# A change to a kernel

A Trainium2 kernel in Tile. Each change is traced through the code before it is run; then its result is given, and at the end why.

## The inputs

From the reference program:

~~~python
D_MODEL = 2048
BATCH = 1
SEQ = 256
DEPTH = 2
DEC_BATCH = 8
DEC_SEQ = 4
PAST_LEN = 2048
PAGE_SIZE = 128
N_MIXERS = 2
N_POOL_LAYERS = (DEPTH + 1) // 2
N_RET_LAYERS = DEPTH // 2
POOL_WINDOWS = (2, 4, 8, 16)
POOL_GROUPS = len(POOL_WINDOWS)
POOL_GW = D_MODEL // POOL_GROUPS
POOL_BUF = max(POOL_WINDOWS) - 1
RET_HEADS = 8
RET_DK = D_MODEL // RET_HEADS
RET_DV = 2 * RET_DK
RET_QK = RET_HEADS * RET_DK
RET_V = RET_HEADS * RET_DV
RET_CHUNK = 128
ROPE_BASE = 10000.0
FFN_DIM = 5632
CONV_W = 3
PLE_DIM = 256
EPS = 1e-6
kernel_name = "hybrid_pool_retention_decoder_step"
F32 = jnp.float32
_drawn_inputs = setup_inputs
def setup_inputs(seed: int = 0) -> dict:
    key = jax.random.key(seed)
    ks = jax.random.split(key, 24)
    nrm = jax.random.normal
    F2 = 2 * FFN_DIM
    return {
        "x_prompt": nrm(ks[0], (BATCH, SEQ, D_MODEL), F32),
        "x_sample": nrm(ks[1], (DEC_BATCH, DEC_SEQ, D_MODEL), F32),
        "p_prompt": nrm(ks[2], (DEPTH, BATCH, SEQ, PLE_DIM), F32),
        "p_sample": nrm(ks[3], (DEPTH, DEC_BATCH, DEC_SEQ, PLE_DIM), F32),
        "state_pool": nrm(ks[4], (N_POOL_LAYERS, DEC_BATCH, POOL_BUF, D_MODEL), F32),
        "state_ret": 0.1 * nrm(ks[5], (N_RET_LAYERS, DEC_BATCH, RET_HEADS, RET_DK, RET_DV), F32),
        "state_conv": nrm(ks[6], (DEPTH, DEC_BATCH, CONV_W - 1, F2), F32),
        "norm_mix": 1.0 + 0.02 * nrm(ks[7], (DEPTH, D_MODEL), F32),
        "norm_ffn": 1.0 + 0.02 * nrm(ks[8], (DEPTH, D_MODEL), F32),
        "norm_ple": 1.0 + 0.02 * nrm(ks[9], (DEPTH, D_MODEL), F32),
        "norm_final": 1.0 + 0.02 * nrm(ks[10], (D_MODEL,), F32),
        "pool_w": nrm(ks[11], (N_POOL_LAYERS, POOL_GROUPS, POOL_GW, POOL_GW), F32) * POOL_GW ** -0.5,
        "pool_scale": 0.5 + 0.05 * nrm(ks[12], (N_POOL_LAYERS, D_MODEL), F32),
        "ret_w_in": nrm(ks[13], (N_RET_LAYERS, D_MODEL, 2 * RET_QK + 2 * RET_V), F32) * D_MODEL ** -0.5,
        "ret_w_out": nrm(ks[14], (N_RET_LAYERS, RET_V, D_MODEL), F32) * RET_V ** -0.5,
        "ffn_w_up": nrm(ks[15], (DEPTH, D_MODEL, F2), F32) * D_MODEL ** -0.5,
        "ffn_conv_w": 0.5 * nrm(ks[16], (DEPTH, CONV_W, F2), F32),
        "ffn_conv_b": 0.01 * nrm(ks[17], (DEPTH, F2), F32),
        "ffn_w_down": nrm(ks[18], (DEPTH, FFN_DIM, D_MODEL), F32) * FFN_DIM ** -0.5,
        "ple_w_proj": nrm(ks[19], (DEPTH, PLE_DIM, D_MODEL), F32) * PLE_DIM ** -0.5,
        "ple_w_gate": nrm(ks[20], (DEPTH, D_MODEL, D_MODEL), F32) * D_MODEL ** -0.5,
    }
def setup_inputs(seed=0):
    import zlib
    import numpy as np
    out = dict(_drawn_inputs(seed))
    spreads = {}
    factors = {'norm_ple': 27.82, 'norm_final': 8.196, 'ffn_conv_b': 6.863}
    for name, (base, spread) in spreads.items():
        noise = np.random.default_rng([zlib.crc32(name.encode()), seed]).standard_normal(out[name].shape)
        drawn = base * np.exp(spread * noise) if base else spread * noise
        out[name] = __import__('jax').numpy.asarray(drawn.astype(out[name].dtype))
    for name, factor in factors.items():
        out[name] = (out[name] * factor).astype(out[name].dtype)
    return out
~~~

## The kernel

This version passes the check below. Parts that the changes do not touch are left out, as marked.

~~~python
from collections import deque
from contextlib import ExitStack
import numpy as np
import concourse.bass as bass
import concourse.tile as tile
from concourse import mybir
from concourse._compat import with_exitstack
F32 = mybir.dt.float32
F32R = mybir.dt.float32r
I32 = mybir.dt.int32
AF = mybir.ActivationFunctionType
ALU = mybir.AluOpType
MUL, ADD, SUB = ALU.mult, ALU.add, ALU.subtract
D = 2048
# ... lines 15 to 17 left out
NT = NP + NS
# ... lines 19 to 22 left out
DV = 512
# ... lines 24 to 28 left out
S_BUFS = 8
# ... lines 30 to 34 left out
PIECE = 1500.0
# ... lines 36 to 38 left out
def _constants():
# ... lines 40 to 44 left out
    for w, win in enumerate(WINDOWS):
# ... lines 46 to 50 left out
        for b in range(8):
            for t in range(4):
                n = 4 * b + t
                for j in range(t - win + 1, t + 1):
                    if j >= 0:
                        pc[4 * b + j, w, n] += 1 / win
                    elif w < 3:
# ... lines 58 to 97 left out
        self.pre, self.after, self.done = pre, after, done
# ... lines 99 to 101 left out
def trunk_kernel(ctx: ExitStack, tc: tile.TileContext, I: dict, O: dict):
    nc = tc.nc
    V, A, T, SP, GP = nc.vector, nc.scalar, nc.tensor, nc.sync, nc.gpsimd
# ... lines 105 to 108 left out
    free = deque(banks)
    kept = [0]
    def sbank():
        return free.popleft()
    def release(b):
        free.append(b)
# ... lines 115 to 117 left out
    x = cst.tile([128, KT, NT], F32, name="x")
    xh = cst.tile([128, KT, NT], F32R, name="xh")
    xl = cst.tile([128, KT, NT], F32R, name="xl")
    rb = cst.tile([128, NT], F32, name="rb")
    rtok = cst.tile([128, 3], F32, name="rtok")
    ssq = cst.tile([128, 3], F32, name="ssq")
    acc = cst.tile([128, NT], F32, name="acc")
# ... lines 125 to 130 stand in the diff
    class Op:
        __slots__ = ("eng", "cost", "fn", "nb", "key", "dep", "end", "late")
        def __init__(self, eng, cost, fn, nb=0, key=None, dep=(), late=0.0):
            self.eng, self.cost, self.fn, self.nb, self.key, self.dep, self.end = eng, cost, fn, nb, key, dep, 0.0
            self.late = late
    def charge(e, cost, at=0.0):
        t = clk[e] = max(clk[e], at) + cost
        return t
    def ov(n, fn, **kw):
        return Op("V", (n + 66) / 0.96, fn, **kw)
    def oa(n, fn, ptr=0, **kw):
        return Op("A", n / 1.2 + 93 * (1 + ptr), fn, **kw)
    def op_(cost, fn, **kw):
        return Op("P", cost, fn, **kw)
    def wait(n):
        return Op("W", n, None)
    def note(k):
        return Op("N", 0, lambda: ready.add(k))
    def chained(c):
        for a, b in zip(c, c[1:]):
            b.dep = (a,)
        return c
    def skew(chains):
# ... lines 154 to 156 left out
        for t in range(len(chains) + max(len(c) for c in chains) - 1):
            for i, c in enumerate(chains):
                if 0 <= t - i < len(c):
                    out.append(c[t - i])
        return out
    def fits(q):
        op = q[0]
        return op.nb <= len(free) - kept[0] and (op.key is None or op.key in ready)
    def inputs(op):
        return max((d.end for d in op.dep), default=0.0) + LAT + op.late
    def run(q):
        op = q.popleft()
        if op.eng in clk:
            op.end = charge(op.eng, op.cost, max(inputs(op), clk["P"] if op.eng != "P" else 0.0))
        if op.fn:
            op.fn()
    def timely(op):
        if op.eng == "N":
            return True
        if op.eng == "P":
            return inputs(op) <= clk["P"]
        return inputs(op) <= clk["P"] + SLACK and clk[op.eng] <= clk["P"] + SLACK
    def drain(q):
        if q and q[0].eng == "W":
            q[0].cost -= 1
            if q[0].cost > 0:
                return
            q.popleft()
        pe = 0
        while q and q[0].eng != "W" and fits(q) and timely(q[0]) and pe < 900:
            if q[0].eng == "P":
                pe += q[0].cost
            run(q)
# ... lines 190 to 200 stand in the diff
        while not cond():
            step()
    def force_key(k):
        force(lambda: k in ready)
    def flush():
        while main or side:
            step()
# ... lines 208 to 216 left out
    def rms_r():
        V.tensor_scalar(ssq, ssq, 1.0 / D, EPS, MUL, ADD)
# ... lines 219 to 225 left out
    def split_hl(hi, lo, src):
        A.copy(hi, src)
        V.tensor_tensor(lo, src, hi.bitcast(F32), SUB)
    def ssq_ops(M):
        if M == 0:
            return [oa(NT, lambda: A.activation(acc, x[:, M], AF.Square))]
# ... lines 232 to 235 left out
        return chained([oa(NT, square), ov(NT, lambda: V.tensor_tensor(acc, acc, sq[0], ADD))])
    def xg_ops(M, ph):
# ... lines 238 to 241 left out
        return chained([oa(NT, lambda: A.activation(xh[:, M], x[:, M], AF.Copy, scale=g), 1), ov(NT, low)])
    def norm_ops(ph, dep=()):
# ... lines 244 to 263 left out
        def keep():
            A.copy(rb, c[0][:, :NT])
            release(c[0])
            ready.add(("rb", ph))
        first = [op_(500, ssum, nb=1, dep=dep), Op("V", 2200, root)]
        if ph == PH_FINAL:
            return chained(first)
        return chained(first + [Op("V", 500, spread), op_(900, bcast, nb=1), oa(NT, keep)])
    lag = []
    def finalize(M, ph):
        a, b = ssq_ops(M), xg_ops(M, ph)
        main.extend([a[0], b[0]])
        main.extend(lag)
        lag[:] = [b[1]] + a[1:]
        if M == 15:
            main.extend(lag)
            last = tuple(lag)
            lag.clear()
            main.extend(norm_ops(ph, last))
# ... lines 283 to 293 left out
        st = ExitStack()
        phase_stack[0] = st
        return st.enter_context(tc.tile_pool(name=name, bufs=1))
    class PoolPhase:
        def loads(self):
            p = self.p = new_pool("poolp")
            t = lambda n, s: p.tile(s, F32, name=n)
            xp = I["x_prompt"][0]
            self.x0, self.x1, self.x4 = t("x0", [128, D]), t("x1", [128, D]), t("x4", [128, 512])
            self.sb, self.sbb = t("sb", [128, D]), t("sbb", [120, 512])
            self.pq, self.pc = t("pq", [128, 4, 272]), t("pc", [128, 6, 32])
            self.prow, self.gbc, self.sqs = t("prow", [128, 128]), t("gbc", [32, D]), t("sqs", [128, D // 2])
            self.sel, self.rsel = t("sel", [128, 2, 128]), t("rsel", [128, 2])
            self.xe, self.ge, self.g4 = t("xe", [120, 256]), t("ge", [120, 256]), t("g4", [128, 512])
            g0 = I["norm_mix"][0]
            x4 = I["x_sample"].rearrange("b t (c f) -> c (b t) f", c=4)
            for i, t in enumerate((self.x0, self.x1)):
                for h in range(2):
                    c = slice(h * (D // 2), (h + 1) * (D // 2))
                    if i == h == 1:
                        for j in range(4):
                            SP.dma_start(self.x4[32 * j:32 * j + 32], x4[j])
                        SP.dma_start(self.pc, I["pc"])
                    SP.dma_start(t[:, c], xp[128 * i:128 * i + 128, c])
                    if i == h == 0:
                        SP.dma_start(ident, I["ident"])
            for a, r in (("norm_mix", 0), ("norm_ffn", 32), ("norm_ple", 64)):
                GP.dma_start(self.prow[r:r + 32], I[a].rearrange("l (k c) -> (l k) c", c=128))
            GP.dma_start(self.prow[96:112], I["norm_final"].rearrange("(k c) -> k c", c=128))
            GP.dma_start(self.prow[112:128], I["pool_scale"].rearrange("l (k c) -> (l k) c", c=128))
            SP.dma_start(self.pq[:, 0], I["pq"][:, 0])
            SP.dma_start(self.sb[0:32], I["x_sample"].rearrange("b t d -> (b t) d"))
            SP.dma_start(self.gbc, g0.partition_broadcast(32))
            SP.dma_start(self.sb[32:88, 0:512], I["state_pool"][0, :, 8:15, 0:512])
            SP.dma_start(self.pq[:, 1], I["pq"][:, 1])
            SP.dma_start(self.sb[32:88, 512:2048], I["state_pool"][0, :, 8:15, 512:2048])
            for i in range(2):
                dma(i)
            SP.dma_start(self.pq[:, 2:4], I["pq"][:, 2:4])
            SP.dma_start(self.sbb, I["state_pool"][0, :, :, 1536:2048])
            for i in range(2, RAW_BUFS):
                dma(i)
            SP.dma_start(self.sel, I["sel"])
            SP.dma_start(self.xe, xp[241:256].rearrange("t (e c) -> (t e) c", e=8))
            for t in range(15):
                SP.dma_start(self.ge[8 * t:8 * t + 8], g0.rearrange("(e c) -> e c", e=8))
            for j in range(4):
                SP.dma_start(self.g4[32 * j:32 * j + 32], g0[512 * j:512 * j + 512].partition_broadcast(32))
        def start(self):
            V.memset(ones, 1.0)
            V.memset(ssq, 1.0)
            for i in range(4):
                if i == 3:
                    A.activation(self.sqs[:, 0:512], self.x4, AF.Square, accum_out=tiny[:, 8:9])
                t = (self.x0, self.x1)[i // 2][:, (i % 2) * (D // 2):(i % 2 + 1) * (D // 2)]
                A.activation(self.sqs[:, 0:D // 2], t, AF.Square, accum_out=tiny[:, 9 + i:10 + i])
# ... lines 350 to 373 left out
            clk["P"] = clk["A"] = clk["V"] = 13500.0
# ... lines 375 to 382 left out
            ops = skew(chains + self.quad(1))
            for n, op in enumerate(ops):
# ... lines 385 to 391 left out
        def direct(self, ops):
            for n, op in enumerate(ops):
                q = deque([op])
                run(q)
                if op.eng == "P" and n >= 4:
# ... lines 397 to 408 left out
        def weigh(self, gi):
            w = self.pq[:, gi]
            self.rdy = [
                oa(144, lambda: A.activation(w[:, 0:144], w[:, 0:144], AF.Copy, scale=rtok[:, 0:1]), 1),
                ov(128, lambda: V.tensor_scalar(w[:, 144:272], w[:, 144:272], rtok[:, 1:2], None, MUL))]
            return list(self.rdy)
        def sbg(self, gi):
            c = slice(512 * gi, 512 * gi + 512)
            return [ov(512, lambda: V.tensor_tensor(self.sb[0:32, c], self.sb[0:32, c], self.gbc[0:32, c], MUL))]
        def quad(self, gi):
            chains = []
            for M in range(4 * gi, 4 * gi + 4):
# ... lines 421 to 442 left out
                chains.append([op_(700 if gi < 3 else 850, prod, nb=1), Op("A", 480, high), Op("V", 440, low)])
                chains[-1][0].dep = tuple(self.rdy)
            return chains
        def last(self):
# ... lines 447 to 457 left out
            def out():
# ... lines 459 to 461 left out
                GP.dma_start(O["pool_s"][0, :, 0:11, :], I["state_pool"][0, :, 4:15, :])
                ready.add("rows")
            main.extend(chained([op_(250, factors, nb=1), Op("V", 150, keep), Op("V", 900, rows)]) + [Op("N", 0, out)])
        def build(self):
            for gi in range(4):
# ... lines 467 to 480 left out
                groups.append(Group(
                    4, wparts(I["pool_w"][0, gi], 0, 0),
                    lambda k, gi=gi: xmov(4 * gi + k),
                    lambda k, gi=gi, need=need: need(4 * gi + k), evac, pre, None, done))
    class FfnPhase:
        def __init__(self, l, ph, nxt):
            self.l, self.ph, self.nxt = l, ph, nxt
        def start(self):
            force(lambda: not side and "rows" in ready)
# ... lines 490 to 500 left out
            for s in range(3):
                SP.dma_start(cst_[:, s], I["ffn_conv_w"][l, s].rearrange("(m c) -> m c", c=128))
            SP.dma_start(cst_[:, 3], I["ffn_conv_b"][l].rearrange("(m c) -> m c", c=128))
            src = I["state_conv"][l].rearrange("b s (j k c) -> (b s) j k c", k=8, c=128)
# ... lines 505 to 523 left out
            side.append(wait(24))
            side.extend(skew([[op_(350, conv_t, nb=1), oa(352, conv_c)]] + [
                [op_(450, lambda j0=j0, j1=j1: state_t(j0, j1), nb=1),
                 oa(512, lambda j0=j0, j1=j1: state_c(j0, j1))] for j0, j1 in ((0, 4), (4, 8), (8, 11))]))
            side.append(note(("conv", l)))
# ... lines 529 to 539 left out
        def up_done(self, q, up, n):
            U, cv, l = self.U, self.cv, self.l
            s0 = 4 * (n % 2)
            mt0 = 4 * q + (FT if up else 0)
# ... lines 544 to 546 left out
            main.append(oa(64, lambda: A.copy(
                uv[:, :, :, 0:2], self.sc[:, mt0:mt0 + 4].rearrange("p q (b t) -> p q b t", t=2))))
            def chain(i):
# ... lines 550 to 553 left out
                def c0():
                    c[0] = self.p.tile([128, 306], F32, tag="cu" if up else "cg", name="c", bufs=4)
                    if not up:
# ... lines 557 to 570 left out
                def lo():
                    V.tensor_tensor(self.hl[:, hs], hf[0], self.hh[:, hs].bitcast(F32), SUB)
                    ready.add(("h", l, 4 * q + i))
                ops = [oa(304, c0, 2), ov(304, lambda: c1(1)), ov(304, lambda: c1(0))]
                if not up:
                    return ops + [oa(304, gate)]
                return ops + [ov(360, prod), oa(NT, lambda: A.copy(self.hh[:, hs], hf[0])), ov(NT, lo)]
            main.extend(skew([chain(i) for i in range(4)]))
            main.append(oa(64, lambda: A.copy(
                self.uls[:, mt0:mt0 + 4].rearrange("p q (b t) -> p q b t", t=2), uv[:, :, :, 4:6])))
            main.append(oa(8, lambda: A.copy(
                self.ulp[:, :, mt0:mt0 + 4].rearrange("p t q -> p q t"), U[:, s0:s0 + 4, 256:258])))
            main.append(note(("u", l, n)))
            if up and q == 10:
                main.append(Op("N", 0, self.tail_state))
        def tail_state(self):
# ... lines 587 to 605 left out
            def pc():
                up = self.p.tile([88, 2, 128], F32, name="ulpt")
                A.copy(up, c["p"][:88, 0:256].rearrange("p (s c) -> p s c", s=2))
                release(c["p"])
                for s in range(2):
                    GP.dma_start(O["conv_p"][l, 0, s].rearrange("(m c) -> m c", c=128), up[:, s])
            side.append(wait(2))
            side.extend(skew([[op_(450, lambda j0=j0, j1=j1: st(j0, j1), nb=1),
                               oa(512, lambda j0=j0, j1=j1: sc(j0, j1))]
                              for j0, j1 in ((0, 4), (4, 8), (8, 11))] + [[op_(250, pt, nb=1), oa(256, pc)]]))
        def build(self):
            l = self.l
            wu, wd = I["ffn_w_up"][l], I["ffn_w_down"][l]
# ... lines 619 to 621 left out
            def up_quad(q, up):
# ... lines 623 to 625 left out
                groups.append(Group(
                    KT, wparts(wu, 0, 512 * q + (FFN if up else 0)), xmov, xneed(self.ph),
                    lambda m, ps: self.up_evac(m, ps, n), pre, None,
                    lambda: self.up_done(q, up, n)))
            quads = [range(max(0, 2 * c - 1), 2 * c + 1) for c in range(6)]
            def down(c):
                kt = range(4 * quads[c][0], 4 * quads[c][-1] + 4)
                for mq in range(4):
# ... lines 634 to 638 left out
                    groups.append(Group(
# ... lines 640 to 649 left out
    class PlePhase:
        def __init__(self, l, ph, nxt):
            self.l, self.ph, self.nxt = l, ph, nxt
        def start(self):
            force(lambda: not side and ("u", self.l, 21) in ready)
# ... lines 655 to 658 left out
            SP.dma_start(pt, I["p_prompt"][l, 0].rearrange("(k p) c -> p k c", p=128))
            SP.dma_start(pts, I["p_sample"][l].rearrange("b t c -> (b t) c"))
# ... lines 661 to 672 left out
            side.append(wait(18))
            side.extend(skew([[op_(300, lambda k=k: tr(k), nb=1),
                               oa(NT, lambda k=k: A.copy(self.ph_[:, k], c[k][:, :NT])),
                               ov(NT, lambda k=k: lo(k))] for k in range(2)]))
            side.append(note(("p", l)))
            if self.nxt == PH_FINAL:
                self.sq = p.tile([128, 4, NT], F32, name="sqf")
                self.yt = p.tile([128, 2, D], F32, name="yt")
                self.ys = p.tile([32, D], F32, name="ys")
        def build(self):
            l, nxt = self.l, self.nxt
            wg, we = I["ple_w_gate"][l], I["ple_w_proj"][l]
            def fin_ops(M):
# ... lines 686 to 702 left out
                return chained([oa(NT, scale, 1), op_(330, tr, nb=1), oa(450, keep)])
            def finish():
# ... lines 705 to 709 left out
                for m in range(4):
                    M = 12 + m
                    fx.append(self.p.tile([128, NT], F32, tag="fx", name="fx", bufs=4))
# ... lines 713 to 720 left out
                for m in range(4):
                    ps = sbank()
                    tp.append(ps)
# ... lines 724 to 732 left out
            def fin_out():
                yp = O["y_p"][0]
                for k in range(2):
                    for h in range(2):
# ... lines 737 to 741 left out
                        SP.dma_start(yp[128 * k:128 * k + 128, c], self.yt[:, k, c])
                V.tensor_scalar(self.ys, self.ys, rtok[:32, 2:3], None, MUL)
                SP.dma_start(O["y_s"].rearrange("b t d -> (b t) d"), self.ys)
            for mq in range(4):
# ... lines 746 to 752 left out
                def eev(m, ps, mq=mq):
# ... lines 754 to 761 left out
                    main.append(ov(NT, lambda: V.tensor_tensor(x[:, M], x[:, M], sg[:, m], ADD)))
                    if M == 15:
                        main.append(note("x15"))
                    a = ssq_ops(M)
                    b = xg_ops(M, nxt) if mq == 3 else []
                    main.append(a[0])
                    main.extend(b[:1])
                    main.extend(lag)
                    lag[:] = a[1:] + b[1:]
                    if M == 15:
                        main.extend(lag)
                        last = (a[-1],)
                        lag.clear()
                        main.extend(norm_ops(nxt, last))
                def edone(mq=mq):
# ... lines 777 to 782 left out
                    main.extend(skew([ssq_ops(M) for M in quad]))
                    main.extend(skew([fin_ops(M) for M in quad]))
                def after(j, mq=mq):
                    if mq == 3 and nxt != PH_FINAL and j < 6:
                        a, b = xg_ops(2 * j, nxt), xg_ops(2 * j + 1, nxt)
                        main.extend([a[0], b[0], a[1], b[1]])
                groups.append(Group(KT, wparts(wg, 0, 512 * mq), xmov, xneed(self.ph), gev,
                                    self.start if mq == 0 else None, after))
                groups.append(Group(2, wparts(we, 0, 512 * mq),
                                    lambda k: (self.ph_[:, k], self.pl_[:, k]),
                                    lambda k: force_key(("p", l)), eev, done=edone))
    class RetPhase:
        def rope(self):
            V.tensor_tensor(self.cos, self.cos, rb, MUL)
            V.tensor_tensor(self.sin, self.sin, rb, MUL)
            ready.add("rope")
        def start(self):
            force(lambda: not side and "x15" in ready)
# ... lines 801 to 803 left out
            main.append(Op("V", 700, self.rope, key=("rb", PH_RET)))
            SP.dma_start(self.cos, I["cos"])
            SP.dma_start(self.sin, I["sin"])
            self.kd = t("kd", [128, HEADS, 2])
            self.bm = t("bm", [128, 4])
            GP.dma_start(self.kd, I["kd"])
            GP.dma_start(self.bm, I["bm"])
# ... lines 811 to 816 stand in the diff
            self.qk = t("qk", [128, 2, 2, NT])
            self.sh, self.sl = t("sch", [128, 384], F32R), t("scl", [128, 384], F32R)
            self.vh, self.vl = t("vth", [128, 2, DV], F32R), t("vtl", [128, 2, DV], F32R)
            self.kh, self.kl = t("kth", [128, 2, DK], F32R), t("ktl", [128, 2, DK], F32R)
            self.sg = t("rsg", [128, 4, NT])
            self.kdf = t("kdf", [128, 2, 32])
            self.qsf = t("qsf", [128, 2, 32])
            self.ksr = t("ksr", [128, DK])
            self.vsf = t("vsf", [128, 4, 32])
            self.vst = t("vst", [128, DV], F32R)
# ... lines 827 to 830 left out
            self.on2 = t("on2", [128, DV])
# ... lines 832 to 834 left out
            self.nb = t("nb", [128, 3])
            self.vv = t("vv", [128, 3])
        def tl(self, tag, shape, bufs, dt=F32):
            return self.p.tile(shape, dt, tag=tag, name=tag, bufs=bufs)
# ... lines 839 to 842 left out
        def qk_done(self, h):
# ... lines 844 to 847 left out
            self.hd = self.tl("hd", [128, 352], 1)
            SP.dma_start(self.hd, I["hd"][h])
            fm = self.fm
            f = fm.rearrange("p (a b) n -> p a b n", b=2)
            def mul(i):
                if i == 0:
                    self.t2 = self.tl("t2", [128, 4 * NT], 1).rearrange("p (a n) -> p a n", a=4)
# ... lines 855 to 858 left out
            def add(i):
                s = self.t2.rearrange("p (a b) n -> p a b n", b=2)
                if i == 0:
                    V.tensor_tensor(self.qk[:, :, 0], f[:, :, 0], s[:, :, 1], SUB)
                else:
                    V.tensor_tensor(self.qk[:, :, 1], f[:, :, 1], s[:, :, 0], ADD)
                    ready.add(("fmq", h))
            for i in range(2):
                main.append(Op("V", 1340, lambda i=i: mul(i)))
            self.rot = [Op("V", 670, lambda i=i: add(i)) for i in range(2)]
            main.extend(self.rot)
            main.append(Op("N", 0, lambda: self.attention(h)))
        def v_evac(self, m, ps, h):
# ... lines 872 to 875 left out
            if m == 3:
                ready.add(("v", h))
        def g_evac(self, m, ps, h):
# ... lines 879 to 881 left out
            def sil():
                A.activation(self.sg[:, m], self.sg[:, m], AF.Silu)
                if m == 3:
                    ready.add(("g", h))
            main.append(oa(NT, sil))
        def attention(self, h):
            g = GAMMA[h]
            q, k = self.qk[:, 0], self.qk[:, 1]
            qs, ks = q[:, :, 256:288], k[:, :, 256:288]
            st = {}
            dm, gx, sk, ds = (self.hd[:, a:b] for a, b in ((0, 256), (256, 288), (288, 320), (320, 352)))
# ... lines 893 to 908 stand in the diff
                st["kr"] = self.tl("kr", [128, 2, 32], 1, F32R)
                A.copy(st["kr"], self.kdf)
            oct_ = lambda t: t.rearrange("p a (r t) -> p (a r) t", t=8)
            kr = lambda: oct_(st["kr"].bitcast(F32))
            kdf = oct_(self.kdf)
            ops, o = [], {}
            def add(name, op, deps=""):
                op.dep = op.dep + tuple(o[d] for d in deps.split())
                o[name] = op
# ... lines 918 to 924 stand in the diff
            krp = stk[:, 256:512].rearrange("p (k r c t) -> p k r c t", k=2, r=4, c=4)
            vsk = stk.rearrange("p (a c t) -> p a c t", c=4, t=8)
            def krep():
                for kk in range(2):
                    A.copy(krp[:, kk], pairs(ks[:, kk]).unsqueeze(2).broadcast_to([128, 4, 4, 8]))
            add("krp", Op("A", 400, krep), "rot")
            add("qsf", ov(64, lambda: V.tensor_tensor(self.qsf, qs, bc(gx), MUL)))
            add("kdf", ov(64, lambda: V.tensor_tensor(self.kdf, ks, bc(sk), MUL)))
# ... lines 933 to 938 left out
            def mask():
                ps = st["sc"]
                f = st["sf"] = self.tl("t2", [128, 4 * NT], 1)[:, 0:384]
# ... lines 942 to 958 left out
            add("sc", op_(1300, scores, nb=1), "rot")
            add("qh0", oa(32, lambda: A.copy(qv[0][:, :, 0:4], qsrc[0])), "qsf")
            add("qh1", oa(32, lambda: A.copy(qv[1][:, :, 0:4], qsrc[1])))
            add("kr", oa(64, kr_), "kdf")
            add("ktr", op_(430, ktrans, nb=1))
            add("ql0", ov(32, lambda: V.tensor_tensor(qv[0][:, :, 32:36], qsrc[0], qv[0][:, :, 0:4].bitcast(F32), SUB)), "qh0")
            add("ql1", ov(32, lambda: V.tensor_tensor(qv[1][:, :, 32:36], qsrc[1], qv[1][:, :, 0:4].bitcast(F32), SUB)), "qh1")
            add("kst0", oa(128, lambda: A.copy(kst[:, :, 0:2], kr().unsqueeze(2).broadcast_to([128, 8, 2, 8]))), "kr")
            add("kst2", ov(64, lambda: V.tensor_tensor(kst[:, :, 2], kdf, kr(), SUB)), "kr")
            add("kst3", ov(64, lambda: V.tensor_tensor(kst[:, :, 3], kdf, kr(), SUB)))
            add("mask", Op("V", 560, mask), "sc")
            add("kd0", oa(256, lambda: kdec(0), 1), "ktr")
            add("kd1", oa(256, lambda: kdec(1), 1))
            add("mh", oa(384, lambda: A.copy(self.sh, st["sf"])), "mask")
            add("kl0", ov(256, lambda: kdecl(0)), "kd0")
            add("kl1", ov(256, lambda: kdecl(1)), "kd1")
            add("ml", ov(384, lambda: V.tensor_tensor(self.sl, st["sf"], self.sh.bitcast(F32), SUB)), "mh")
# ... lines 976 to 984 left out
                V.tensor_tensor(self.ssf, st["st"][:, 256:288], ds, MUL)
                release(st["st"])
            add("stk", op_(1100, stacks, nb=1), "kst0 kst3")
            add("ksr", oa(256, lambda: A.copy(self.ksr, st["st"][:, 0:256])), "stk")
            add("ssf", ov(32, smask), "stk")
            ops.append(note(("qk", h)))
            add("ssh", oa(32, lambda: A.copy(self.ssh, self.ssf)), "ssf")
            add("ssg", ov(32, lambda: V.tensor_scalar(self.ssg, self.ssh.bitcast(F32), self.bm[:, 3:4], None, MUL)), "ssh")
            add("sss", ov(32, lambda: V.scalar_tensor_tensor(self.sss, self.ssf, self.bm[:, 2:3], self.ssg, MUL, ADD)), "ssg")
            add("km0", ov(256, lambda: km_(0)), "ksr")
            add("km1", ov(256, lambda: km_(1)))
            def vr_():
                st["vr"] = self.tl("vr", [128, 4, 32], 1, F32R)
# ... lines 998 to 1006 left out
            def vkeepl(mt):
# ... lines 1008 to 1010 left out
                if mt == 1:
                    ready.add(("fmv", h))
            def vstack():
                ps = st["vs"] = sbank()
                for m in range(4):
                    to_tr(ps[:, 128 * m:128 * m + 128], vsk[:, 4 * m:4 * m + 4].rearrange("p r c t -> p (r c t)"), 128)
# ... lines 1017 to 1019 left out
            def vh_():
                A.copy(vsk[:, :, 0], vr())
                A.copy(vsk[:, :, 2], vr())
            def vl_():
                V.tensor_tensor(vsk[:, :, 1], vsf, vr(), SUB)
                V.tensor_tensor(vsk[:, :, 3], vsf, vr(), SUB)
            add("vr", oa(128, vr_, key=("v", h)))
            add("vt0", op_(430, lambda: vtrans(0), nb=1))
            add("vt1", op_(430, lambda: vtrans(1), nb=1))
            add("vh", Op("A", 400, vh_), "vr")
            add("vl", Op("V", 400, vl_), "vr")
            add("vk0", oa(512, lambda: vkeep(0), 1), "vt0")
            add("vk1", oa(512, lambda: vkeep(1), 1), "vt1")
            add("vl0", ov(512, lambda: vkeepl(0)), "vk0")
            add("vl1", ov(512, lambda: vkeepl(1)), "vk1")
            add("vst", op_(430, vstack, nb=1), "vh vl")
            add("vsk", oa(512, vskeep), "vst")
            on = [None, None, self.on2]
            def oprompt(i):
                o = st["o", i] = sbank()
                for mt in range(i + 1):
                    c = slice(128 * (i + mt), 128 * (i + mt) + 128)
                    three(o, (self.sh[:, c], self.sl[:, c]), (self.vh[:, mt], self.vl[:, mt]), mt == 0, mt == i)
            def okeep(i):
                on[i] = self.tl("on", [128, DV], 2)
# ... lines 1045 to 1050 left out
            def pstate(kk):
                if kk == 0:
                    st["so"] = self.tl("t2", [128, 4 * NT], 1)[:, 0:2 * DV].rearrange("p (k v) -> p k v", k=2)
# ... lines 1054 to 1058 left out
            def pkeep(kk):
                A.copy(st["so"][:, kk], st["p", kk])
                release(st["p", kk])
                if kk == 1:
                    GP.dma_start(O["ret_p"][0, 0, h].rearrange("(k p) v -> p k v", p=128), st["so"])
                    ready.add(("pst", h))
            def sh_(b, kk):
                st["sh", b, kk] = self.tl("Sh", [128, DV], 3, F32R)
                A.copy(st["sh", b, kk], st["S", b][:, kk])
            def sl_(b, kk):
                st["sl", b, kk] = self.tl("Sl", [128, DV], 3, F32R)
                V.tensor_tensor(st["sl", b, kk], st["S", b][:, kk], st["sh", b, kk].bitcast(F32), SUB)
            def km_(par):
                st["km", par] = self.tl("Km", [128, DK], 2, F32R)
                V.tensor_scalar(st["km", par], self.ksr, self.bm[:, par:par + 1], None, MUL)
            def upd(par, kk):
                for r in range(4):
                    rows = slice(32 * r, 32 * r + 32)
                    ps = st["u", 2 * r + par, kk] = sbank()
                    T.matmul(ps, st["km", par][rows, 128 * kk:128 * kk + 128], self.vst[rows], start=True, stop=True)
            def snew(n):
                b, kk = where(n)
# ... lines 1081 to 1086 stand in the diff
                    st["os"] = sbank()
                o = st["os"]
                lq = self.qb[:, kk, 64 * b:64 * b + 64]
                T.matmul(o[:64], lq, st["sh", n], start=n % 4 == 0, stop=False)
                T.matmul(o[:64], lq, st["sl", n], start=False, stop=n % 4 == 3)
                if n == 0:
                    T.matmul(o[:32], self.sss, self.vst, start=False, stop=False)
            def osum(u):
                if u == 0:
                    A.copy(self.on2[:64], st["os"][:64])
                else:
                    V.tensor_tensor(self.on2[:64], self.on2[:64], st["os"][:64], ADD)
                release(st["os"])
            def fold():
                V.tensor_tensor(self.on2[:32], self.on2[:32], self.on2[32:64], ADD)
            def half(n):
# ... lines 1103 to 1109 stand in the diff
                    V.tensor_tensor(st["sl", n], st["S", n], st["sh", n].bitcast(F32), SUB)
                add(f"sl{n}", ov(512, lo), f"sh{n}")
            add("op0", op_(650, lambda: oprompt(0), nb=1), "vl0 ml")
            half(0)
            add("op1", op_(1300, lambda: oprompt(1), nb=1), "vl1")
            add("ok0", oa(512, lambda: okeep(0)), "op0")
            half_lo(0)
            add("ok1", oa(512, lambda: okeep(1)), "op1")
            add("ps0", op_(1300, lambda: pstate(0), nb=1), "kl1 vl1")
            half(1)
            add("gs0", ov(580, lambda: gstat(0)), "ok0")
            add("ps1", op_(1300, lambda: pstate(1), nb=1))
            add("pk0", oa(512, lambda: pkeep(0)), "ps0")
# ... lines 1123 to 1146 stand in the diff
                V.tensor_scalar(self.vv, self.mv[:, :, 1], EPS, None, ADD)
                rsqrt(self.rs, self.vv, tiny[:, 4:7])
                V.scalar_tensor_tensor(self.nb, self.mv[:, :, 0], -1.0, self.rs, MUL, MUL)
            def gnorm(i):
                n = 32 if i == 2 else 128
                A.activation(on[i][:n], on[i][:n], AF.Identity, bias=self.nb[:n, i:i + 1], scale=self.rs[:n, i:i + 1])
            def otrans(m):
                c = slice(128 * m, 128 * m + 128)
# ... lines 1155 to 1159 left out
                V.tensor_tensor(self.sg[:, m], st["ot", m][:, :NT], self.sg[:, m], MUL)
                release(st["ot", m])
            def hlo(m):
                hs = 4 * (h % 2) + m
                V.tensor_tensor(self.hl[:, hs], self.sg[:, m], self.hh[:, hs].bitcast(F32), SUB)
                ready.add(("rh", h, m))
                if m == 3:
# ... lines 1167 to 1181 stand in the diff
            need = xneed(PH_RET)
            def gA(h):
                def parts(k):
                    r = slice(128 * k, 128 * k + 256)
                    return [(wi[r, DK * h:DK * h + DK], 0, 256), (wi[r, D + DK * h:D + DK * h + DK], 256, 512)]
                groups.append(Group(KT, parts, xmov, need, lambda m, ps: self.qk_evac(m, ps, h),
                                    self.start if h == 0 else None, None, lambda: self.qk_done(h), "A"))
            def gB(h):
                groups.append(Group(KT, wparts(wi, 0, 2 * D + DV * h), xmov, need,
                                    lambda m, ps: self.v_evac(m, ps, h), eng="A"))
            def gC(h):
                groups.append(Group(KT, wparts(wi, 0, 2 * D + HEADS * DV + DV * h), xmov, need,
                                    lambda m, ps: self.g_evac(m, ps, h)))
            def gO(h):
                for mq in range(4):
# ... lines 1197 to 1201 left out
                    groups.append(Group(4, wparts(wo, DV * h, 512 * mq),
# ... lines 1203 to 1213 left out
    ret = RetPhase()
# ... lines 1215 to 1222 left out
    def dma(i):
# ... lines 1224 to 1227 left out
        for ap, c0, c1 in g.parts(2 * j):
            SP.dma_start(t[:, :, c0:c1], ap.rearrange("(k p) c -> p k c", p=128))
        there[i] = charge("D", PIECE, clk["P"]) + 2000
    def split_hi(i):
        if i < len(pieces):
            h = wp.tile([128, 2, 512], F32R, tag="hi", name="hi", bufs=SPLIT_BUFS)
            A.copy(h, raw[i])
            spl[i] = h
            there[i] = charge("A", 950, max(clk["P"], there[i])) + LAT
    def split_lo(i):
        if i < len(pieces):
# ... lines 1239 to 1242 left out
            there[i] = charge("V", 1135, max(clk["P"], there[i])) + LAT
    there = {}
    with tc.manual_schedule():
        pool.loads()
        pool.start()
        for i, (g, j) in enumerate(pieces):
# ... lines 1249 to 1258 left out
            clk["P"] = max(clk["P"], there.pop(i))
            for m in range(4):
# ... lines 1261 to 1269 left out
                charge("P", TICK)
                if m == 2:
                    split_lo(i + AHEAD)
                if last:
                    g.evac(m, ps)
                    release(ps)
                    charge(g.eng, 400, clk["P"] + LAT)
                    if m == 3 and g.done:
                        g.done()
                if m == 3 and g.after:
                    g.after(j)
                tick()
        flush()
        phase_stack[0].close()
_INS = ["x_prompt", "x_sample", "p_prompt", "p_sample", "state_pool", "state_ret", "state_conv",
        "norm_mix", "norm_ffn", "norm_ple", "norm_final", "pool_w", "pool_scale", "ret_w_in", "ret_w_out",
        "ffn_w_up", "ffn_conv_w", "ffn_conv_b", "ffn_w_down", "ple_w_proj", "ple_w_gate"]
_OUTS = [("y_p", (1, 256, 2048)), ("y_s", (8, 4, 2048)), ("pool_p", (1, 1, 15, 2048)),
         ("pool_s", (1, 8, 15, 2048)), ("ret_p", (1, 1, 8, 256, 512)), ("ret_s", (1, 8, 8, 256, 512)),
         ("conv_p", (2, 1, 2, 11264)), ("conv_s", (2, 8, 2, 11264))]
def kernel(**inputs):
    import concourse.bacc as _bacc
# ... lines 1292 to 1294 left out
    arrays, I, O = {}, {}, {}
    data = {n: np.asarray(inputs[n]) for n in _INS}
    data.update(_constants())
    for n, a in data.items():
        a = np.ascontiguousarray(a)
        arrays["in_" + n] = a
        I[n] = nc.dram_tensor("in_" + n, a.shape, mybir.dt.from_np(a.dtype), kind="ExternalInput").ap()
    for n, s in _OUTS:
        O[n] = nc.dram_tensor("out_" + n, s, F32, kind="ExternalOutput").ap()
    with _tile.TileContext(nc) as tc:
        trunk_kernel(tc, I, O)
    r = _run(nc, [arrays], core_ids=[0])
    return tuple(r.results[0]["out_" + n] for n, _ in _OUTS)
~~~

## The check

Each version is built for the chip and then run in the instruction-level simulator with its race detector on. The run must end, and the outputs must be finite and agree with the reference within bounds. A version can fail by a data race, a semaphore race, a deadlock, NaN or inf, wrong values, a read of memory that it has not written, or a refusal by the build. The simulator fills memory that was never written with NaN and refuses most reads of bytes that still belong to an earlier tile. Tile gives a tile its slot at its first write; tiles of one tag take their slots in the order in which the code first writes them, while other ready work may be reordered; a deadlock over slots is found when the kernel is built. The race detector takes semaphore waits and drains, with what follows from them, as order. Queue order serves between TensorE's matmuls and transposes, except in the row-tile case below; on another engine it does not order a compute instruction's write after an earlier compute instruction's read, whatever the distance. It also counts as data races, when nothing orders them, two engines on one PSUM bank and 32-partition quadrant, reads included; two matmuls from different row tiles of one tiling mode into one bank and quadrant; and two Pool instructions in which different Q7 cores both read or both write the same 16 partitions, the cores being counted from each operand's start partition. A wait on an engine's compute instruction covers its earlier compute instructions. Most reads of SBUF or PSUM bytes last written under another tensor's name are refused, padding included.

## Change 1, to the kernel above

~~~diff
--- before.py
+++ after.py
@@ -125,6 +125,7 @@
     diag = acc
     main = deque()
     side = deque()
+    back = deque()
     ready = set()
     xphase = [None] * KT
     clk = {"P": 0.0, "V": 0.0, "A": 0.0, "D": 0.0}
@@ -190,11 +191,14 @@
     def tick():
         drain(main)
         drain(side)
+        drain(back)
     def step():
         if main and fits(main):
             run(main)
         elif side and fits(side):
             run(side)
+        elif back:
+            run(back)
         else:
             raise RuntimeError("nothing can run")
     def force(cond):
@@ -811,6 +815,7 @@
             self.hh, self.hl = t("rhh", [128, 8, NT], F32R), t("rhl", [128, 8, NT], F32R)
             self.qb = t("qb", [128, 2, 544], F32R)
             GP.memset(self.qb.bitcast(F32), 0.0)
+            self.stored = ()
             self.mv = t("mv", [128, 3, 2])
             V.memset(self.mv, 1.0)
             self.fm = t("fm", [128, 4, NT])
@@ -893,16 +898,21 @@
             bc = lambda t: t.unsqueeze(1).broadcast_to([128, 2, 32])
             def where(n):
                 return 2 * (n % 4) + n // 8, (n // 4) % 2
-            def load_s(n):
+            def load_s(n, dep=()):
                 b, kk = where(n)
-                st["S", n] = self.tl("S", [128, DV], S_BUFS)
-                SP.dma_start(st["S", n], I["state_ret"][0, b, h, 128 * kk:128 * kk + 128])
-                ld = Op("D", 0, None)
-                ld.end = charge("D", PIECE / 2, clk["P"]) + 2000
-                o[f"sh{n}"].dep += (ld,)
-            def loads(n0, n1):
-                for n in range(n0, n1):
-                    load_s(n)
+                ld = Op("D", PIECE / 2, None, dep=dep, late=3500.0 if dep else 0.0)
+                def load():
+                    st["S", n] = self.tl("S", [128, DV], S_BUFS)
+                    SP.dma_start(st["S", n], I["state_ret"][0, b, h, 128 * kk:128 * kk + 128])
+                    here = Op("D", 0, None)
+                    here.end = ld.end + 2000
+                    o[f"sh{n}"].dep += (here,)
+                    ready.add(("S", h, n))
+                ld.fn = load
+                back.append(ld)
+            def loads():
+                for n in range(S_BUFS):
+                    load_s(n, self.stored[n:n + 1])
             qv = [self.qb[:, kk].rearrange("p (b c) -> p b c", c=68) for kk in range(2)]
             qsrc = [self.qsf[:, kk].rearrange("p (b t) -> p b t", t=4) for kk in range(2)]
             def kr_():
@@ -918,7 +928,7 @@
                 ops.append(op)
                 return op
             o["rot"] = self.rot[1]
-            ops.append(Op("N", 0, lambda: loads(0, S_BUFS)))
+            ops.append(Op("N", 0, loads))
             pairs = lambda t: t.rearrange("p (r t) -> p r t", t=8)
             stk = self.tl("stk", [128, 512], 1)
             kst = stk[:, 0:256].rearrange("p (a c t) -> p a c t", c=4, t=8)
@@ -1081,6 +1091,10 @@
                 V.scalar_tensor_tensor(st["S", n], st["S", n], g ** 4, st["u", b, kk], MUL, ADD)
                 release(st["u", b, kk])
                 GP.dma_start(O["ret_s"][0, b, h, 128 * kk:128 * kk + 128], st["S", n])
+                if n + S_BUFS < 16:
+                    load_s(n + S_BUFS, (o[f"sn{n}"],))
+                else:
+                    self.stored = self.stored[1 - S_BUFS:] + (o[f"sn{n}"],)
             def outer(n):
                 b, kk = where(n)
                 if n % 4 == 0:
@@ -1103,7 +1117,7 @@
                 def hi():
                     st["sh", n] = self.tl("Sh", [128, DV], 3, F32R)
                     A.copy(st["sh", n], st["S", n])
-                add(f"sh{n}", oa(512, hi), f"out{n - 3}" if n >= 3 else "")
+                add(f"sh{n}", oa(512, hi, key=("S", h, n)), f"out{n - 3}" if n >= 3 else "")
             def half_lo(n):
                 def lo():
                     st["sl", n] = self.tl("Sl", [128, DV], 3, F32R)
@@ -1123,24 +1137,21 @@
             half_lo(1)
             add("gs1", ov(580, lambda: gstat(1)), "ok1")
             add("pk1", oa(512, lambda: pkeep(1)), "ps1")
-            def unit(u):
+            def new_state(n):
+                add(f"sn{n}", ov(512, lambda: snew(n)), f"up{n // 4}")
+            def update(u):
+                add(f"up{u}", op_(430, lambda: upd(u // 2, u % 2), nb=4), "km1 vsk")
+            for u in range(4):
                 for n in range(4 * u, 4 * u + 4):
+                    if u > 0:
+                        new_state(n - 4)
                     add(f"out{n}", op_(460 + (230 if n == 0 else 0), lambda n=n: outer(n), nb=0 if n % 4 else 1),
                         f"sl{n}" + (" sss vsk" if n == 0 else ""))
-                    if n in (6, 10):
-                        m = n // 4 - 1
-                        add(f"ld{m}", Op("P", 0, lambda: loads(4 * m + S_BUFS, 4 * m + S_BUFS + 4), late=3500.0), f"sn{4 * m + 3}")
                     if n < 14:
                         half(n + 2)
                         half_lo(n + 2)
-                add(f"os{u}", (oa if u == 0 else ov)(512, lambda: osum(u)), f"out{4 * u + 3}")
-            def update(u):
-                add(f"up{u}", op_(430, lambda: upd(u // 2, u % 2), nb=4), "km1 vsk")
-                for n in range(4 * u, 4 * u + 4):
-                    add(f"sn{n}", ov(512, lambda n=n: snew(n)), f"up{u}")
-            for u in range(4):
-                unit(u)
-                if u < 3:
+                add(f"os{u}", (oa if u == 0 else ov)(512, lambda u=u: osum(u)), f"out{4 * u + 3}")
+                if u < 3 or h < 7:
                     update(u)
             add("fold", ov(512, fold), "os3")
             def grs():
@@ -1167,15 +1178,22 @@
                     ready.add(("hid", h))
             add("gs2", ov(580, lambda: gstat(2)))
             add("grs", Op("V", 2200, grs))
+            for n in range(12, 15 if h < 7 else 12):
+                new_state(n)
             for i in range(3):
                 add(f"gn{i}", oa(512, lambda i=i: gnorm(i), 2), "grs")
-            update(3)
+            if h < 7:
+                new_state(15)
             hid = skew([[op_(330, lambda m=m: otrans(m), nb=1, key=("g", h)),
                          ov(NT, lambda m=m: hmul(m)),
                          oa(NT, lambda m=m: A.copy(self.hh[:, 4 * (h % 2) + m], self.sg[:, m])),
                          ov(NT, lambda m=m: hlo(m))] for m in range(4)])
             hid[0].dep = (o["gn2"],)
             ops += hid
+            if h == 7:
+                update(3)
+                for n in range(12, 16):
+                    new_state(n)
             side.extend(ops)
         def build(self):
             wi, wo = I["ret_w_in"][0], I["ret_w_out"][0]
~~~

### Trace

1. The diff, in order.
 - A third queue `back = deque()`.
 - `tick` drains it last; `step` runs its head when neither `main` nor `side` fits.
 - `RetPhase.start` sets `self.stored = ()`.
 - `load_s` no longer allocates at once. It builds an `Op("D", ...)` whose `load` allocates tag "S" (8 slots), issues the SP DMA, appends a dep to `sh{n}` and adds `("S", h, n)` to `ready`.
 - `loads` takes no arguments and makes 8 such ops.
 - `snew(n)` queues load n+8, or records `sn{n}` in `self.stored`.
 - `sh{n}` gains a key.
 - The unit loop puts `sn{n-4}` before `out{n}`. `up3` moves ahead of `fold` for h < 7 and after `hid` for h = 7.
 - `sn12`-`sn14` follow `grs`, and `sn15` follows the `gn` ops.

2. `back` as a host queue. `drain(back)` calls `fits`: nb is 0 and key is None, so it fits. `timely` takes the last branch, and `clk` has a "D" entry. `run` charges "D" with `inputs(op)`, which has `default=0.0` for an empty dep. `op.end` is set before `op.fn()`, so `here.end = ld.end + 2000` reads a set value. If `clk["D"]` is far ahead, ticks skip the load, but `step` runs it unconditionally once the other two queues are stuck. The raise needs `back` empty while neither `main` nor `side` fits; step 4 tests that for the keys `("S", h, n)`.

3. Names in the closures. `o` inside `load` is the dictionary of `attention`; the lists `o` in `oprompt` and `outer` are local to those functions. `o[f"sh{n}"]` exists because `half(n)` runs for n = 0..15 (0, 1, then n+2 up to 15) while `attention` builds its ops, before any side op runs. `ld` is local to each `load_s` call. `Op("N", 0, loads)` calls `loads()` with no arguments, which matches. The lambdas in the u loop bind `u=u` or `n=n`; `new_state` and `update` have n and u as their own parameters.

4. Can a key `("S", h, n)` be awaited by an op that precedes the load's creation? Side order for h = 0: `loads` first, giving loads 0..7 in `back`; then `sh0`, `sh1`.
 - n = 0: `out0`, `sh2`, with load 2 queued.
 - n = 4: `sn0` queues load 8; `out4`; `sh6`.
 - n = 6: `sn2`, `out6`, `sh8`, which needs load 8, queued at n = 4.
 - n = 13: `sn9`, `out13`, `sh15`, which needs load 15, queued by `sn7` at n = 11.
 In general `sh{n+2}` needs `sn{n-6}`, and `sn{n-4}` has already run. The queue is never empty while a key is missing.

5. Slots of "S". Load n+8 is issued after `snew(n)`, which holds the last accesses to tile n: the vector update and `GP.dma_start(O["ret_s"]...)`. Earlier readers `sh{n}` and `sl{n}` precede `out{n}`, hence precede `sn{n}`. The sn ops come in order 0..15 and `back` is FIFO, so allocations are 0..15 in order. When load 8 first writes, tile 0 has had every access issued, so its release lies earlier in program order; likewise load 15 after `sn7`. Does the next head overtake? Its `loads` op stands in `side` behind all of head h's ops, including `sn15`. `self.stored[1 - S_BUFS:]` keeps the last 7 and adds one, so after sn8..sn15 it holds exactly eight, and load n of head h+1 depends on `sn{8+n}`, whose tile is the slot-mate. In head 0 the slices of `()` are empty.

6. Does the store's read stay ordered before the new load's write? The Trainium skill's DMA page says nothing orders DMAs across engines; a completion semaphore does. The new tile of the same tag takes its slot only after the old tile's release, which depends on all accessors, the store included, and the waits come from the dependency tracking. SP may stall there, with weight DMAs behind it. The store waits for `snew`, that for `up`, and those for earlier instructions in program order. No wait points forward, so no cycle forms.

7. Does `snew` overwrite S before it is split? For n = 0, `sl0` reads S 0 before `out0`; `sn0` stands at n = 4. For n = 12, `sl12` is added at n = 10 and `sn12` comes after `grs`. Each sn also follows its `up`: `up0` follows unit 0, and `sn0`..`sn3` lie in unit 1. Bank keys match: n = 9 gives b = 2*1+1 = 3, kk = 0; `up2` is par 1, kk 0, writing `st["u", 2r+1, 0]`, and r = 1 gives 3.

8. PSUM banks. `up0` takes four after `os0` released its bank. At n = 4 `sn0` frees one, then `out4` takes one: four held in total, no more than `up` alone. `sn1`..`sn3` free the rest before `os1`, and `os1` frees its own before `up1` asks for four. No op between `out4` and `os1` other than the out ops, which have nb 0, wants a bank. After `up3` (h < 7) come `fold`, `gs2`, `grs`, `sn12`-`sn14`, the gn ops and `sn15`, all nb 0; `otrans` follows. The group code's reservations in `kept` are in left-out lines; held banks do not rise above four, so the printed lines show no new shortage.

9. Reuse of a bank freed by `sn0` for `out4`: the bank was written by row tile 0, read by VectorE, then written by a full-height matmul. The read is a tracked dependency on the tile of that bank, so the later matmul waits for VectorE, which itself waited for the first matmul. Likewise the four `upd` row tiles use four separate banks, and a bank given to another r later has a VectorE read between. The PSUM rule of the Trainium skill, guarding by bank and quadrant, is met.

10. Tags "Sh" and "Sl", three slots. At n = 0, sh0..sh2 are live after `out0`; `sh3` comes after `out1`, with tile 0 last read by `out0`. Order among these is unchanged by the sn ops. "Km" and `self.vst`: `up3` of head h precedes head h+1's `km0` and `vsk` in `side`. For h = 7 nothing rewrites them.

11. End of phase, h = 7. `up3` and `sn12`-`sn15` are the last side ops; `ksr`-derived Km and `vst` stay in the pool. The following phase's start contains `force(lambda: not side ...)`, so they are issued before the pool is replaced. `back` is not in that condition; could it hold a load? Loads 8..15 each feed a keyed `sh`, so all have run once `side` is empty. `sn8`..`sn15` only extend `self.stored`. `flush` ignoring `back` is safe for the same reason.

12. Arithmetic: `osum` binds `u`; `on2` is accumulated over the four units, then `fold`, `gs2`, `grs`; the moved sn ops touch only S and u banks. For h < 7 all sixteen states are updated and stored; for h = 7, 0..11 in the units and 12..15 at the end. Sixteen each, none twice.

13. Weighing. The riskiest new access is the deferred SP load into a slot whose old tile is still being stored. It is closed by the load being queued inside `snew(n)` after that store, with FIFO order in `back`, and by the key on `sh{n}`. The remaining doubt is bank reservation in the left-out group lines. The forecast is that the version will pass.

Verdict before the run: it passes the check (chance of passing: 88 in 100).

### Result

The version passed the check.

## Why change 1 passed

A near version deadlocked:

~~~text
DeadlockException: Deadlock detected!
Tile S_11447 (needed by I-11448, InstDMACopy from kernel.py::904) is waiting for a slot of tag 'S' (without tag= or offset=, a tile's tag is its name) of pool 'ret' (bufs=8); all of that tag's slots are held by S_11431, S_11433, S_11435, S_11437, S_11439, S_11441, S_11443, S_11445.
If the tiles on a line above must be live at the same time, raise bufs= for their tag or give some of them another tag.
  line 1310, in kernel: with _tile.TileContext(nc) as tc:
~~~

From that version to this one (the hunks that bear on the fault; 8 others are left out):

~~~diff
--- before.py
+++ after.py
@@ -899,14 +899,19 @@
             def where(n):
                 return 2 * (n % 4) + n // 8, (n // 4) % 2
-            def load_s(n):
+            def load_s(n, dep=()):
                 b, kk = where(n)
-                st["S", n] = self.tl("S", [128, DV], S_BUFS)
-                SP.dma_start(st["S", n], I["state_ret"][0, b, h, 128 * kk:128 * kk + 128])
-                ld = Op("D", 0, None)
-                ld.end = charge("D", PIECE / 2, clk["P"]) + 2000
-                o[f"sh{n}"].dep += (ld,)
-            def loads(n0, n1):
-                for n in range(n0, n1):
-                    load_s(n)
+                ld = Op("D", PIECE / 2, None, dep=dep, late=3500.0 if dep else 0.0)
+                def load():
+                    st["S", n] = self.tl("S", [128, DV], S_BUFS)
+                    SP.dma_start(st["S", n], I["state_ret"][0, b, h, 128 * kk:128 * kk + 128])
+                    here = Op("D", 0, None)
+                    here.end = ld.end + 2000
+                    o[f"sh{n}"].dep += (here,)
+                    ready.add(("S", h, n))
+                ld.fn = load
+                back.append(ld)
+            def loads():
+                for n in range(S_BUFS):
+                    load_s(n, self.stored[n:n + 1])
             qv = [self.qb[:, kk].rearrange("p (b c) -> p b c", c=68) for kk in range(2)]
             qsrc = [self.qsf[:, kk].rearrange("p (b t) -> p b t", t=4) for kk in range(2)]
@@ -1087,4 +1092,8 @@
                 release(st["u", b, kk])
                 GP.dma_start(O["ret_s"][0, b, h, 128 * kk:128 * kk + 128], st["S", n])
+                if n + S_BUFS < 16:
+                    load_s(n + S_BUFS, (o[f"sn{n}"],))
+                else:
+                    self.stored = self.stored[1 - S_BUFS:] + (o[f"sn{n}"],)
             def outer(n):
                 b, kk = where(n)
@@ -1106,13 +1115,8 @@
                 V.tensor_tensor(self.on2[:32], self.on2[:32], self.on2[32:64], ADD)
             def half(n):
-                if n >= S_BUFS:
-                    def load():
-                        load_s(n)
-                        ready.add(("S", h, n))
-                    back.append(Op("P", 0, load, dep=(o[f"sn{n - S_BUFS}"],), late=3500.0))
                 def hi():
                     st["sh", n] = self.tl("Sh", [128, DV], 3, F32R)
                     A.copy(st["sh", n], st["S", n])
-                add(f"sh{n}", oa(512, hi, key=("S", h, n) if n >= S_BUFS else None), f"out{n - 3}" if n >= 3 else "")
+                add(f"sh{n}", oa(512, hi, key=("S", h, n)), f"out{n - 3}" if n >= 3 else "")
             def half_lo(n):
                 def lo():
~~~

It could most easily have broken in the refill of an "S" slot: tile n+8 must not be first written before the code has issued the last accesses to tile n. Here `load_s(n + S_BUFS, (o[f"sn{n}"],))` stands inside `snew`, after the vector update and `GP.dma_start(O["ret_s"]...)`, so the load does not exist in `back` until those are issued. The kernel before the change got the same order from place: `ld{m}` stood in `side` after `sn{4m+3}`.

The near version appended loads 8 to 15 inside `half(n)`, while `attention` was still building its ops, with `dep=(o[f"sn{n - S_BUFS}"],)`. That dependency is only a time estimate: an op that has not run has `end` 0.0, so `inputs(op)` is LAT plus 3500, which `clk["P"]` has long passed. `drain(back)` could therefore issue a load before its `sn`.

The message shows this: eight "S" tiles hold every slot, and S_11447 is the ninth in an evenly numbered run, so nine loads were issued back to back. It gives no n; likely loads 0 to 7 followed by load 8. The deciding rule comes from the code (`dep` gates time, not issue) together with the message's slot rule.

On a chip. No chip run of this version is shown, and a pass in the simulator leaves that open.

The trace in hindsight. Step 5 decided it: load n+8 comes after `snew(n)`, which holds tile n's last accesses, and FIFO order in `back` does the rest. Step 4 settles the other side, that no key `("S", h, n)` is awaited before its load is queued; recounted, `sh8` needs load 8 from `sn0` at n = 4, and `sh15` needs load 15 from `sn7` at n = 11. No step that the verdict rests on is false; step 3 only misnames the `o` of `oprompt` and `outer`, which are PSUM banks from `sbank()`, not lists. Step 8 rested on left-out lines for `kept`, and step 6 on Tile's release tracking; the pass settles both for the simulator's build and run. The trace did not mention that an unrun `dep` counts as time 0.0, the weakness behind the near version's deadlock.

To carry over. When slot refills move to their own host queue, check that each load is queued only after its slot-mate's last access has been issued. A `dep` that only compares modelled end times does not hold back an op whose predecessor has not run.
